# A change to a kernel

A Trainium2 kernel in raw Bass. Each change is traced through the code before it is run; then its result is given, and at the end why.

## The inputs

From the reference program:

~~~python
D_MODEL = 1024
BATCH = 1
SEQ = 256
DEPTH = 2
N_META = 16
BLOCK = 128
N_PAD = BLOCK - N_META
FOX_HEADS = 8
FOX_HEAD_DIM = D_MODEL // 16
FOX_WIDTH = FOX_HEADS * FOX_HEAD_DIM
GLA_HEADS = 4
GLA_WIDTH = D_MODEL // 2
GLA_DV = GLA_WIDTH // GLA_HEADS
GLA_DK = GLA_DV // 2
GLA_KWIDTH = GLA_HEADS * GLA_DK
GLA_GATE_RANK = 16
GLA_GATE_TEMP = 16.0
D_FF = ((8 * D_MODEL // 3 + 127) // 128) * 128
RMS_EPS = 1e-6
SPLIT_SIZES = (FOX_WIDTH, FOX_WIDTH, FOX_WIDTH, FOX_HEADS, GLA_KWIDTH, GLA_KWIDTH, GLA_WIDTH, GLA_GATE_RANK, GLA_WIDTH, D_MODEL, D_MODEL)
N_IN = 3 * FOX_WIDTH + FOX_HEADS + 2 * GLA_KWIDTH + 2 * GLA_WIDTH + GLA_GATE_RANK + 2 * D_MODEL
N_A_LAYERS = DEPTH // 2
N_B_LAYERS = DEPTH - N_A_LAYERS
MEM_TOKENS = 256
D_FF_2 = 2816
HEAD_DIM = 64
MEM_HEADS = 4
MEM_WIDTH = MEM_HEADS * HEAD_DIM
MLSTM_HEADS = 4
MLSTM_HEAD_DIM = 192
MLSTM_WIDTH = MLSTM_HEADS * MLSTM_HEAD_DIM
MLSTM_CHUNK = 128
CONV_WIDTH = 4
HEADS_PER_GROUP = 4
NUM_BUCKETS = 32
def setup_inputs(seed=0):
    out = dict(first_inputs(seed))
    for name, value in second_inputs(seed + 1).items():
        if name != "x":
            out[name + "_2"] = value
    return out
def setup_inputs(seed=0):
    import zlib
    import numpy as np
    out = dict(_drawn_inputs(seed))
    spreads = {}
    factors = {'g_gla_out': 2.799,
     'g_pre_ffn2': 3.656,
     'g_post_ffn2': 5.236,
     'ffn1_norm_2': 8.0,
     'ffn2_norm_2': 8.0,
     'mix_norm_2': 7.617,
     'mem_norm_2': 8.0,
     'mem_q_norm_2': 8.0,
     'mem_k_norm_2': 8.0,
     'a_h_norm_2': 41.966,
     'b_q_norm_2': 42.457,
     'kv_norm_2': 33.094,
     'kv_k_norm_2': 37.492,
     'rel_bias_2': 50.829}
    for name, (base, spread) in spreads.items():
        noise = np.random.default_rng([zlib.crc32(name.encode()), seed]).standard_normal(out[name].shape)
        drawn = base * np.exp(spread * noise) if base else spread * noise
        out[name] = __import__('jax').numpy.asarray(drawn.astype(out[name].dtype))
    for name, factor in factors.items():
        out[name] = (out[name] * factor).astype(out[name].dtype)
    return out
~~~

## The kernel

This version passes the check below. Parts that the changes do not touch are left out, as marked.

~~~python
import math
from contextlib import ExitStack
import numpy as np
import concourse.bass as bass
from concourse import mybir
F32 = mybir.dt.float32
F32R = mybir.dt.float32r
ALU = mybir.AluOpType
ACT = mybir.ActivationFunctionType
AX_X = mybir.AxisListType.X
P = 128
D = 1024
KD = D // P
SEQ = 256
N_META = 16
T1 = N_META + SEQ
# ... lines 17 to 20 left out
NEG = -1e30
RING = 7
# ... lines 23 to 28 stand in the diff
FOX_W = FOX_HEADS * HD
GLA_HEADS, GLA_DK, GLA_DV = 4, 64, 128
# ... lines 31 to 39 left out
DIL_HEADS = 4
# ... lines 41 to 108 left out
B_HEAD = [("bq", 0, s) for s in (0, 2, 4, 1)]
B_ORDER = [("bq", 0, 3), ("bq", 0, 5), ("mkv", 1, 0), ("bq", 0, 6), ("mkv", 1, 1), ("bq", 0, 7), ("mkv", 1, 2), ("mkv", 1, 3)]
B_NORMS = (B_HEAD + B_ORDER)[0:10]
B_GROUPS = [(0, (0, 1, 2)), (12, (3, 4, 5)), (None, (6,)), (24, (7,)), (None, (8,)), (28, (9,))]
B_GROUP_AT, B_GROUP_STEP = (2, 4, 5, 6, 7, 8), (1, 4, 5, 6, 7, 8)
B_UNIT_STEP, B_MEM_STEP, B_TURN_STEP = 3, 10, 10
B_IDLE, B_EARLY = 4, 4
B_ROW_AT = (4, 6, 8)
B_BANK = (0, 2, 3, 6, 1, 4, 5, 7)
# ... lines 118 to 149 left out
    for L in range(DEPTH):
# ... lines 151 to 192 left out
        self.first, self.banks = 0, 2
def weave(main, sides, count):
    count.step = 0
    for _ in main:
        count.step += 1
        for g in sides:
            next(g, None)
    for g in sides:
        for _ in g:
            for o in sides:
                if o is not g:
                    next(o, None)
# ... lines 205 to 217 left out
def program(nc, IN, out):
    ctx = ExitStack()
    sems = {}
    def S(name):
        if name not in sems:
            sems[name] = ctx.enter_context(nc.semaphore(name))
        return sems[name]
    E, A, V, G, Y = nc.tensor, nc.scalar, nc.vector, nc.gpsimd, nc.sync
    plan = weights(IN)
    UNITS = len(plan)
    AT = {key: u for u, (key, *_) in enumerate(plan)}
# ... lines 229 to 246 left out
    stat_a, stat_b, cols_a = fixed.take("stat_a", 8), fixed.take("stat_b", 8), fixed.take("cols_a", 8)
# ... lines 248 to 278 left out
    T = SEQ
# ... lines 280 to 282 left out
    k_sh = keep.take("k_sh", 6, T)
# ... lines 284 to 318 left out
    b_q = mb.take("b_q", 8, T)
    hd = mb.pair("hd", 6, T)
    b_km = mb.take("b_km", 2, T)
    b_vm = mb.take("b_vm", 2, 256)
    SSb = [mb.take(f"ssb{i}", 3 * T) for i in range(2)]
    PPb = [mb.take(f"ppb{i}", 3 * T) for i in range(3)]
    masks = CONST_AT["causal"][0]
    PTb = [mb.take(f"ptb{i}", 3 * T) for i in range(2)] + [cst[:, masks:masks + 3 * T]]
    dgb = [mb.take(f"dgb{i}", P) for i in range(2)]
# ... lines 328 to 341 left out
    bank = [ctx.enter_context(nc.psum_tensor(f"bank{i}", [P, 512], F32)) for i in range(8)]
    def C(name):
        a, w = CONST_AT[name]
        return cst[:, a:a + w]
# ... lines 346 to 357 left out
    def slab(t, u):
        _, _, rows, a, w = plan[u]
        return t[0:rows, u % RING, 0:a * w].rearrange("p (a b) -> p a b", a=a)
    def flat(t, u):
        _, _, rows, a, w = plan[u]
# ... lines 363 to 371 left out
        L, g = (i, 3) if kind == "m" else (i // 2, 1 + 4 * (i % 2))
# ... lines 373 to 396 left out
    MEM_UNITS = [(pair, i, t0, n, 2 * pair + hh, hh) for pair in range(2) for i, (t0, n) in enumerate(TOK_TILES2) for hh in range(2)]
    MEM_N = len(MEM_UNITS)
    B_UNITS_N = 2 * DIL_HEADS
# ... lines 400 to 402 left out
    def query_scale(at, pair, tile, hh):
        c0 = at + 4 * pair + 2 * tile + hh
        return rq[:, c0:c0 + 1]
# ... lines 406 to 414 stand in the diff
        pair, i, hh = n // 4, n // 2 % 2, n % 2
        return pair, i, hh, TOK_TILES2[i][0], TOK_TILES2[i][0] + P
    def mem_pair(m):
        return m // 2, m % 2, TOK_TILES2[m % 2][0]
    def b_raw(n):
        name, _, s = B_NORMS[n]
        return b_q[:, s, :] if name == "bq" else b_km[:, s, :]
    def sync_program():
# ... lines 423 to 427 left out
        for u, (key, pieces, rows, a, w) in enumerate(plan):
# ... lines 429 to 431 left out
            if u >= RING:
                Y.wait_ge(S("used"), u - RING + 1)
# ... lines 434 to 441 left out
    def gpsimd_program():
# ... lines 443 to 466 left out
        for L in range(DEPTH):
            u = AT["d", 2 * L, NF - 1]
            G.wait_ge(S("used"), u + 1)
# ... lines 470 to 479 left out
            ones = C("ones")[0:1, :].unsqueeze(1).broadcast_to([1, FOX_HEADS // 2, T1])
            for odd, r in ((0, 64), (1, 0)):
                for dst, row in ((qa, r + 1), (ka, r)):
                    G.dma_start(dst[row:row + 1, odd::2, :], ones).then_inc(S("aug"), 16)
# ... lines 484 to 489 left out
        G.wait_ge(S("used"), u + 1)
        G.dma_start(ms, IN["mem_2"][0].rearrange("(t p) d -> p t d", p=P)).then_inc(S("mem_in"), 16)
        u = AT["d", 4, NF - 1]
        G.wait_ge(S("used"), u + 1)
# ... lines 494 to 500 left out
        G.wait_ge(S("used"), u + 1)
# ... lines 502 to 509 left out
    def tensor_program():
# ... lines 511 to 518 stand in the diff
            E.wait_ge(lo_ready[u % RING], u // RING + 1)
            for k in K:
                mm(out_, w(k, 1), x(k, 0), False, False)
            for k in K:
                m = mm(out_, w(k, 0), x(k, 1), False, last and k == K[-1])
            return m
        def xin(cols):
            return lambda k, part: (xh, xl)[part][:, k, cols[0]:cols[1]]
        def slab_cols(u, c0, w):
            return lambda k, part: slab((whi, wlo)[part], u)[:, k, c0:c0 + w]
        def stat(cols, b, after=None):
# ... lines 530 to 544 left out
        def head(slabs, x, fill, stat_at=None):
            n = x(0, 0).shape[1]
            def low(k):
                E.wait_ge(S("xlo"), KD * fill + k + 1)
                for b, M, u in slabs:
                    m = mm(bank[b][0:M, 0:n], slab(whi, u)[:, k, 0:M], x(k, 1), False, k == KD - 1)
                    if k == KD - 1:
                        m.then_inc(S("used"), 1)
# ... lines 553 to 573 left out
        def next_bank():
            i = c.proj - c.first
            if c.banks == MIX_FIRST:
                before = [j for j in range(i) if MIX_BANKS[j] == MIX_BANKS[i]]
                if before:
                    E.wait_ge(S("evac"), c.first + before[-1] + 1)
# ... lines 580 to 585 left out
        def project(key, x, M=P):
# ... lines 587 to 589 left out
            products(bank[b][0:M, 0:n], u, slab_cols(u, 0, M), x).then_inc(S("used"), 1)
# ... lines 591 to 633 left out
        def ffn(F):
# ... lines 635 to 645 left out
            for j in range(J, NF):
# ... lines 647 to 673 left out
                if F == 7 and j in RES_AT:
# ... lines 675 to 679 left out
                    for k in range(4):
                        t0, d0 = N_META + q // 2 * P, 4 * (q % 2)
# ... lines 682 to 756 left out
        def mixer1(L):
            x, xq = xin(cols1), xin(out_cols1[L])
            q0, q1 = out_cols1[L]
            def main():
# ... lines 761 to 781 left out
            def gla():
# ... lines 783 to 834 left out
                for h in H:
# ... lines 836 to 849 left out
                    mm(bank[4][:, 0:T1], C("mean128"), (xa, ybuf[:, 5:7, :])[h % 2][:, 1, :], True, True).then_inc(S("go_ms"), 1)
                    yield
            tv0 = c.tv
            def fox():
# ... lines 854 to 857 left out
                for i in range(FOX_N + 3):
                    if i < FOX_N:
                        pair, tl, t0, n, h, hh, W = units[i]
# ... lines 861 to 863 left out
                        mm(bank[2][:, 0:W], qa[:, h, t0:t0 + P], ka[:, h, 0:W], True, True).then_inc(S("fox_s"), 1)
                    if 0 <= i - 2 < FOX_N:
                        pair, tl, t0, n, h, hh, W = units[i - 2]
# ... lines 867 to 875 left out
                    if 0 <= i - 3 < FOX_N:
                        pair, tl, t0, n, h, hh, W = units[i - 3]
# ... lines 878 to 883 left out
                        for st, (s0, ns) in enumerate(key_tiles(W)):
                            m = mm(bank[6][:, t0:t0 + n], fox_v(pair, st)[:, HD * hh:HD * hh + P],
                                   ybuf_pt[(i - 3) % 2][:, st * P:st * P + n], hh == 0 and st == 0, hh == 1 and s0 + ns == W)
                        m.then_inc(S("fox_pv"), 1)
                    yield
            weave(main(), [gla(), fox()], c)
            for s in range(4):
                for name in MIX_OUT[L]:
                    u, o = AT[name, L, s], ofp if name == "fo" else ogp
                    for q in range(2):
# ... lines 894 to 896 left out
                        elif s == q == 0 and name == "fo":
                            E.wait_ge(S("fox_o"), 4 * L + 4)
# ... lines 899 to 908 stand in the diff
                E.wait_ge(S("m_free"), KD * L + 6 + d % 2 + 1)
                products(bank[d][:, 0:out_cols[1] - out_cols[0]], u, slab_cols(u, 0, P), xin(out_cols)).then_inc(S("used"), 1)
        def mixer2a():
            x = xin(cols2)
            xm = lambda k, part: a_mp[part][:, k, :]
            tv0, hn0, out0 = c.tv, c.hn, c.out
            taken = lambda key: c.first + A_TAKEN[key] + 1
            def main():
# ... lines 917 to 928 left out
                for n, k in enumerate(A_CELL_ROWS):
# ... lines 930 to 945 left out
                    for d, u in enumerate(us):
                        m = mm(bank[A_BANK[d]][:, 0:T], slab(whi, u)[:, k, :], cellp[1][:, k, :], False, n == KD - 1)
                        if n == KD - 1:
                            m.then_inc(S("used"), 1)
                    yield
            def turns():
                for n, key in enumerate(A_VALUES):
                    while c.step < A_STEP[key] + 1:
                        yield
                    E.wait_ge(S("evac"), taken(key))
                    if c.tv > 0:
                        E.wait_ge(S("tv_c"), c.tv)
                    turn_values([vz[:, 0, :], vz[:, 1, :]], n % 2, TOK_TILES2, 6)
                    yield
            def norms():
                for n, key in enumerate(A_NORMS):
                    while c.step < A_STEP[key] + 2:
                        yield
                    E.wait_ge(S("hn_sq"), hn0 + n + 1)
                    if n > 1:
                        E.wait_ge(S("hn_rs"), hn0 + n - 1)
                    if c.mub > 0:
                        E.wait_ge(S("a_w"), 2 * c.mub)
                    if key[0] == "aq":
                        for tile in range(2):
                            m = mm(bank[A_NORM_BANK[n]][:, 2 * tile:2 * tile + 2], hsq[:, n % 2, tile * P:tile * P + P], C("mean64")[:, HALVES], True, True)
                    else:
                        m = mm(bank[A_NORM_BANK[n]][:, 0:T], C("mean64"), hsq[:, n % 2, :], True, True)
                        c.out += 1
                    m.then_inc(S("hn_ms"), 1)
                    c.hn += 1
                    yield
# ... lines 978 to 1029 left out
            def memory():
                for m, step in enumerate(A_MEM_AT):
                    pair, tl, t0 = mem_pair(m)
# ... lines 1033 to 1039 left out
                    for hh in range(2):
                        mm(bank[2][:, hh * T:hh * T + T], a_qm[:, pair, t0:t0 + P], a_km[:, 2 * pair + hh, :], True, True).then_inc(S("mem_s"), 1)
# ... lines 1042 to 1052 left out
                    if tl == 0:
                        E.wait_ge(S("tv_c"), tv0 + 1 + A_VALUES.index(("mkv", 2 + pair)))
# ... lines 1055 to 1062 left out
            xo = lambda k, part: cellp[part][:, k, :]
            for d in range(A_EARLY, KD):
                u = AT["awo", 0, d]
                products(bank[A_BANK[d]][:, 0:T], u, slab_cols(u, 0, P), xo).then_inc(S("used"), 1)
        def shared_kv():
# ... lines 1068 to 1070 left out
            def main():
                head_projects(keys[0:HEAD], x, FILL["kv"])
                yield
                for key in keys[HEAD:]:
                    project(key, x)
                    yield
                yield
            def norms():
                while c.step < 2:
                    yield
                for i in range(6):
                    E.wait_ge(S("hn_sq"), c.hn + 1)
                    E.wait_ge(S("hn_rs"), c.hn - 1)
                    mm(bank[6 + i % 2][:, 0:T], C("mean64"), ksq[:, i, :], True, True).then_inc(S("hn_ms"), 1)
                    c.hn += 1
                    c.out += 1
                    yield
            def turns():
                for i, step in enumerate(KV_TURN):
                    while c.step < step:
                        yield
                    E.wait_ge(S("evac"), c.first + KV_ORDER.index(6 + i) + 1)
                    if c.tv > 0:
                        E.wait_ge(S("tv_c"), c.tv)
                    turn_values(kzb, i % 2, TOK_TILES2, 5)
                    yield
            weave(main(), [norms(), turns()], c)
        def mixer2b():
            x = xin(cols2)
            xm = lambda k, part: b_mp[part][:, k, :]
            xo = lambda k, part: hd[part][:, k, :] if k < 6 else b_hm[part][:, k - 6, :]
            hn0, tv0, out0 = c.hn, c.tv, c.out
            def main():
                head_projects(B_HEAD, x, FILL["b"])
                yield
                for i, key in enumerate(B_ORDER, HEAD):
                    if key[0] == "mkv":
                        E.wait_ge(S("mp_lo"), 2 * KD)
                    if i >= HEAD + 2:
                        E.wait_ge(S("evac"), c.proj - 1)
# ... lines 1111 to 1122 stand in the diff
            def norms():
                for q, (at, members) in enumerate(B_GROUPS):
                    while c.step < B_GROUP_AT[q]:
                        yield
                    E.wait_ge(S("hn_sq"), hn0 + members[-1] + 1)
                    if q == 0:
                        E.wait_ge(S("evac"), c.first + 1)
                    else:
                        E.wait_ge(S("hn_rs"), hn0 + q)
                    if at is None:
                        m = mm(bank[7][:, 0:T], C("mean64"), bsq[:, members[0] % 6, :], True, True)
                    else:
                        for j, n in enumerate(members):
                            for tile in range(2):
                                m = mm(bank[7][:, 4 * j + 2 * tile:4 * j + 2 * tile + 2], bsq[:, n % 6, tile * P:tile * P + P], C("mean64")[:, HALVES], True, True)
                    m.then_inc(S("hn_ms"), 1)
            def turns():
                for s in range(2):
                    while c.step < B_TURN_STEP + s:
                        yield
                    E.wait_ge(S("evac"), c.first + 10 + s + 1)
                    E.wait_ge(S("hn_rs"), hn0 + len(B_GROUPS))
                    E.wait_ge(S("tv_c"), c.tv)
                    turn_values([b_vz[:, 0, :], b_vz[:, 1, :]], s, TOK_TILES2, 7)
            def scores(b):
                pair, i, groups = B_BATCHES[b]
                t0 = TOK_TILES2[i][0]
                W = t0 + P
                E.wait_ge(S("evac"), c.first + (3, 6)[pair])
# ... lines 1152 to 1160 stand in the diff
                for n in range(B_UNITS_N + 3):
                    while c.step < B_UNIT_STEP + n:
# ... lines 1163 to 1168 stand in the diff
                        E.wait_ge(S("b_c"), n - 2)
# ... lines 1170 to 1175 stand in the diff
                                    m = mm(b_outs(g)[half_rows(hh), t0:t0 + P], v_sh[:, k, v:v + HD],
# ... lines 1177 to 1191 stand in the diff
                        yield
                    m, odd = i // 2, i % 2
                    if not odd and m < MEM_PAIRS:
# ... lines 1195 to 1201 stand in the diff
                            R = half_rows(hh)
# ... lines 1203 to 1211 stand in the diff
                                ins = mm(bank[1][:, hh * T + st * P:hh * T + st * P + P], b_pp[(m - 1) % 2][:, hh, st * P:st * P + P], dgm[hh], True, True)
                        ins.then_inc(S("mem_t"), 1)
                    if odd and m > 0:
                        pair, tl, t0 = mem_pair(m - 1)
# ... lines 1216 to 1218 left out
                        elif tl == 0:
                            E.wait_ge(S("mem_o"), 2 + pair)
                        for st in range(2):
                            for hh in range(2):
                                v = (2 * pair + hh) * HD
                                ins = mm(bank[7][half_rows(hh), t0:t0 + P], b_vm[:, st, v:v + HD], b_pt[(m - 1) % 2][:, hh, st * P:st * P + P], st == 0, st == 1)
                                if st == 1:
                                    ins.then_inc(S("mem_pv"), 1)
            weave(main(), [norms(), turns(), dilated(), memory()], c)
            E.wait_ge(S("mem_o"), 4)
# ... lines 1229 to 1235 stand in the diff
        E.wait_ge(S("par0"), 16)
        E.transpose(bank[0][0:P, 0:16], g1[0:16, :], ident[0:16, 0:16]).then_inc(S("gain_t"), 1)
        turn_rows()
        E.wait_ge(S("gains"), 1)
        for L in range(DEPTH):
# ... lines 1241 to 1253 left out
    def scalar_program():
# ... lines 1255 to 1265 left out
        def hi_until(n):
            while c.hi < min(n, UNITS):
                u = c.hi
                A.wait_ge(full[u % RING], full_at[u])
                if u >= RING:
                    A.wait_ge(S("used"), u - RING + 1)
                A.activation(flat(whi, u), flat(wraw, u), ACT.Copy).then_inc(S("hi"), 1)
# ... lines 1273 to 1275 left out
        def squares(src, n, ready, part=range(KD)):
# ... lines 1277 to 1297 left out
        def in_squares(name, cols, part=range(KD)):
            squares(lambda k: hT[:, k, cols[0]:cols[1]], cols[1] - cols[0], lambda k: wait_h(A, H_OF_FILL[name], k), part)
        def fill_high(name, cols, k):
            wait_h(A, H_OF_FILL[name], k)
            dst = b_mp[0][:, k, :] if name == "kv" else xh[:, k, cols[0]:cols[1]]
            A.activation(dst, hT[:, k, cols[0]:cols[1]], ACT.Copy, scale=fill_gain(name)(k)).then_inc(S("xhi"), 1)
# ... lines 1304 to 1406 left out
        def mixer1(L):
            q0, q1 = out_cols1[L]
            def main():
# ... lines 1410 to 1567 left out
        def mixer2a():
# ... lines 1569 to 1587 left out
            def main():
# ... lines 1589 to 1616 left out
            def turns():
                for key in A_VALUES:
                    while c.step < A_STEP[key] + 1:
                        yield
                    name, s = key
                    if name == "av":
                        turned([a_v[:, i, s * P:s * P + P] for i in range(2)], TOK_TILES2, 6)
                    else:
                        turned([a_vm[:, 3 * HD * (2 * i + s - 2):3 * HD * (2 * i + s - 2) + 4 * HD].rearrange("p (b c) -> p b c", c=P)[:, :, 0:HD]
                                for i in range(2)], TOK_TILES2, 6, True)
                    yield
            def norms():
                for n, key in enumerate(A_NORMS):
                    while c.step < A_STEP[key] + 2:
                        yield
                    A.wait_ge(S("hn_ms"), hn0 + n + 1)
                    if key[0] == "aq":
                        rsqrt(rq[:, 24 + 4 * key[1]:28 + 4 * key[1]], bank[A_NORM_BANK[n]][:, 0:4], "hn_rsq")
                    else:
                        rsqrt(hsq[:, n % 2, :], bank[A_NORM_BANK[n]][:, 0:T], "hn_rsq")
                    c.hn += 1
                    yield
# ... lines 1639 to 1646 left out
            def silus():
                for h in range(ML_HEADS):
# ... lines 1649 to 1653 left out
                    R = slice(r0, r0 + n)
# ... lines 1655 to 1690 left out
            def memory():
                for m, step in enumerate(A_MEM_AT):
                    pair, tl, t0 = mem_pair(m)
# ... lines 1694 to 1719 left out
        def shared_kv():
            def square(s):
                A.wait_ge(S("evac"), c.first + KV_ORDER.index(s) + 1)
                A.activation(ksq[:, s, :], kraw[:, s, :], ACT.Square).then_inc(S("hn_sq"), 1)
            def main():
                c.first = c.proj
                in_squares("kv", cols2)
                hi_until(AT["kv", 0, 0] + HEAD + 1)
                stat(cols2, 7)
                for s in range(HEAD):
                    square(s)
                yield
                for i, s in enumerate(KV_ORDER[HEAD:]):
                    ahead(("kv", 0, s))
                    if s < 6:
                        square(s)
                    fill_high("f6", cols2, i)
                    yield
                yield
            def norms():
                while c.step < 2:
                    yield
                for i in range(6):
                    A.wait_ge(S("hn_ms"), c.hn + 1)
                    rsqrt(ksq[:, i, :], bank[6 + i % 2][:, 0:T], "hn_rsq")
                    c.hn += 1
                    yield
            def turns():
                for s, step in enumerate(KV_TURN):
                    while c.step < step:
                        yield
                    turned([v_sh[:, i, s * P:s * P + P] for i in range(2)], TOK_TILES2, 5)
                    yield
# ... lines 1753 to 1756 left out
        def mixer2b():
            hn0 = c.hn
            def square(n):
                A.wait_ge(S("evac"), c.first + n + 1)
                A.activation(bsq[:, n % 6, :], b_raw(n), ACT.Square).then_inc(S("hn_sq"), 1)
            def main():
# ... lines 1763 to 1781 left out
            def norms():
                for q, (at, members) in enumerate(B_GROUPS):
                    while c.step < B_GROUP_STEP[q]:
                        yield
                    A.wait_ge(S("hn_ms"), hn0 + q + 1)
                    if at is None:
                        rsqrt(bsq[:, members[0] % 6, :], bank[7][:, 0:T], "hn_rsq")
                    else:
                        rsqrt(rq[:, at:at + 4 * len(members)], bank[7][:, 0:4 * len(members)], "hn_rsq")
            def turns():
                for s in range(2):
# ... lines 1793 to 1799 stand in the diff
                    for e in B_SCALES[n]:
                        z = e % 2
                        A.wait_ge(S("b_r"), e + 1)
# ... lines 1803 to 1818 stand in the diff
                        if e >= 3:
                            A.wait_ge(S("b_t"), e - 2)
# ... lines 1821 to 1834 stand in the diff
                        yield
                    m, odd = i // 2, i % 2
                    stats = (stat_b, cols_a)
                    if odd and m < MEM_PAIRS:
# ... lines 1839 to 1841 left out
                        for hh in range(2):
                            ins = A.activation(dgm[hh], ident, ACT.Copy, scale=stats[m % 2][:, 6 + hh:7 + hh])
                        ins.then_inc(S("mem_d"), 1)
                    if not odd and m > 0:
# ... lines 1846 to 1848 left out
                        A.activation(b_pt[(m - 1) % 2], bank[1].rearrange("p (a t) -> p a t", a=2), ACT.Copy).then_inc(S("mem_c"), 1)
                    if not odd and m < MEM_PAIRS:
                        A.wait_ge(S("mem_nm"), MEM_PAIRS + m + 1)
                        if m == 0:
                            A.wait_ge(S("used"), AT["mkv", 1, 3] + 1)
                        elif m >= 2:
                            A.wait_ge(S("mem_t"), MEM_PAIRS + m - 1)
                        exp_ln()
                        for hh in range(2):
                            pair, tl, t0 = mem_pair(m)
                            A.activation(b_pp[m % 2][:, hh, :], bank[4 + hh][:, 0:T], ACT.Exp, bias=stats[m % 2][:, 2 + hh:3 + hh], scale=query_scale(24, pair, tl, hh),
                                         accum_out=stats[m % 2][:, 4 + hh:5 + hh]).then_inc(S("mem_e"), 1)
                    if odd and m > 0:
                        pair, tl, t0 = mem_pair(m - 1)
                        if tl == 1:
                            A.wait_ge(S("mem_pv"), MEM_N + 2 * m)
                            A.activation(b_hm[0][:, pair, :], bank[7][:, 0:T], ACT.Copy).then_inc(S("mem_oh"), 1)
            def squares_of():
                for i in range(HEAD, len(B_NORMS)):
# ... lines 1868 to 1874 stand in the diff
                if d > 0:
                    fill_high("f7", cols2, d - 1)
# ... lines 1877 to 1888 left out
        for L in range(DEPTH):
# ... lines 1890 to 1899 left out
    def vector_program():
# ... lines 1901 to 1968 left out
        def to_lo(dst, src, hi, ready, n):
            V.wait_ge(S(ready), n)
            return V.tensor_tensor(dst, src, hi.bitcast(F32), ALU.subtract)
# ... lines 1972 to 2088 left out
                        V.tensor_tensor(zb[i % 2][:, 0:w], b[:, 0:w], scaled, ALU.mult).then_inc(S("evac"), 1)
                    else:
                        V.tensor_copy(zb[i % 2][:, 0:w], b[:, 0:w]).then_inc(S("evac"), 1)
# ... lines 2092 to 2108 left out
                V.tensor_tensor(rst2[0:GATE_RANK, :], b[0:GATE_RANK, 0:T1], rst[0:GATE_RANK, :], ALU.mult).then_inc(S("evac"), 1)
                b = took(("gq", L, 0))
                V.scalar_tensor_tensor(gq[:, 0, :], b[:, 0:T1], GLA_DK ** -0.5, rst, ALU.mult, ALU.mult).then_inc(S("evac"), 1)
                b = took(("gq", L, 1))
                V.scalar_tensor_tensor(gq[:, 1, :], b[:, 0:T1], GLA_DK ** -0.5, rst, ALU.mult, ALU.mult).then_inc(S("evac"), 1)
                for q in range(2):
                    b = took(("gk", L, q))
                    V.tensor_tensor(gk[:, q, :], b[:, 0:T1], rst, ALU.mult).then_inc(S("evac"), 1)
# ... lines 2117 to 2127 left out
                    V.scalar_tensor_tensor(dst[64:128, 2 * s + 1, a0:a1], b[64:128, 0:a1 - a0], scale, rst[64:128, a0:a1], ALU.mult, ALU.mult).then_inc(S("evac"), 1)
# ... lines 2129 to 2141 left out
                        own(V.tensor_tensor_scan(cum, C("ones")[H8, :], cum, 0.0, ALU.mult, ALU.add))
# ... lines 2143 to 2148 left out
                            own(V.tensor_tensor_scan(z, C("ones"), z, 0.0, ALU.mult, ALU.add))
# ... lines 2150 to 2155 left out
                    V.tensor_tensor(gr[:, i, q0:q1], b[:, 0:q1 - q0], rst[:, q0:q1], ALU.mult).then_inc(S("evac"), 1)
# ... lines 2157 to 2162 left out
                    V.tensor_tensor(smh[:, i, q0:q1], b[:, 0:q1 - q0], rst[:, q0:q1], ALU.mult).then_inc(S("evac"), 1)
# ... lines 2164 to 2329 left out
        def mixer2a():
# ... lines 2331 to 2370 left out
                V.tensor_tensor(cf, b[32:36, 0:T], rst[H4, N_META:T1], ALU.mult).then_inc(S("evac"), 1)
# ... lines 2372 to 2412 left out
                own(V.tensor_tensor_scan(cf, C("ones")[H4, 0:T], cf, 0.0, ALU.mult, ALU.add))
# ... lines 2414 to 2417 left out
                own(V.tensor_tensor_scan(mu, C("ones")[H4, 0:T], ci, 0.0, ALU.mult, ALU.max))
# ... lines 2419 to 2439 left out
            def norms():
                for n, key in enumerate(A_NORMS):
# ... lines 2442 to 2448 left out
                    else:
                        rsqrt(hsq[:, n % 2, :], bank[A_NORM_BANK[n]][:, 0:T], "hn_rs")
                        V.wait_ge(S("hn_rs"), hn0 + n + 1)
                        for hh in range(2):
                            R = slice(64 * hh, 64 * hh + 64)
# ... lines 2454 to 2458 left out
            def cells():
                for h in range(ML_HEADS):
# ... lines 2461 to 2489 left out
                    for q, (i, r0, n) in enumerate(A_PIECES[h]):
                        R = slice(r0, r0 + n)
                        ins = V.scalar_tensor_tensor(cell[i][R], bank[3][R, q * T:q * T + T], gain3[R, i:i + 1], tmp[R, 1, :], ALU.mult, ALU.mult)
                    ins.then_inc(S("a_cn"), 1)
            def memory():
                for m, step in enumerate(A_MEM_AT):
                    pair, tl, t0 = mem_pair(m)
# ... lines 2497 to 2529 left out
        def shared_kv():
# ... lines 2531 to 2533 left out
                V.tensor_tensor(kraw[:, s, :], b[:, 0:T], rs, ALU.mult).then_inc(S("evac"), 1)
            def main():
# ... lines 2536 to 2550 left out
                        V.tensor_tensor(kzb[s % 2], b[:, 0:T], rs, ALU.mult).then_inc(S("evac"), 1)
# ... lines 2552 to 2554 left out
            def norms():
                while c.step < 3:
                    yield
                for i in range(6):
                    V.wait_ge(S("hn_rsq"), c.hn + 1)
                    V.wait_ge(S("evac"), c.first + KV_ORDER.index(i) + 1)
                    rsqrt(ksq[:, i, :], bank[6 + i % 2][:, 0:T], "hn_rs")
                    V.wait_ge(S("hn_rs"), c.hn + 1)
                    V.scalar_tensor_tensor(k_sh[:, i, :], kraw[:, i, :], gain2[:, 77:78], ksq[:, i, :], ALU.mult, ALU.mult).then_inc(S("hn_out"), 1)
                    c.hn += 1
                    yield
# ... lines 2566 to 2569 left out
        def mixer2b():
            hn0 = c.hn
            rs = rst[:, N_META:T1]
            def take(i):
                name, _, s = key = (B_HEAD + B_ORDER)[i]
                V.wait_ge(S("used"), AT[key] + 1)
# ... lines 2576 to 2585 left out
            def main():
# ... lines 2587 to 2605 left out
            def norms():
                for q, (at, members) in enumerate(B_GROUPS):
                    while c.step < B_GROUP_STEP[q]:
                        yield
                    V.wait_ge(S("hn_rsq"), hn0 + q + 1)
                    if at is None:
                        n = members[0]
                        rsqrt(bsq[:, n % 6, :], bank[7][:, 0:T], "hn_rs")
                        V.wait_ge(S("hn_rs"), hn0 + q + 1)
                        V.wait_ge(S("evac"), c.first + n + 1)
                        V.scalar_tensor_tensor(b_raw(n), b_raw(n), gain2[:, 75:76], bsq[:, n % 6, :], ALU.mult, ALU.mult).then_inc(S("hn_out"), 1)
                    else:
                        rsqrt(rq[:, at:at + 4 * len(members)], bank[7][:, 0:4 * len(members)], "hn_rs")
                        V.wait_ge(S("hn_rs"), hn0 + q + 1)
            def add_bias(b):
                pair, i, groups = B_BATCHES[b]
                W = TOK_TILES2[i][0] + P
                if b == 0:
                    V.wait_ge(S("bias_in"), 16 * 12)
                V.wait_ge(S("b_s"), 2 * b + 2)
                V.wait_ge(S("hn_rs"), hn0 + pair + 1)
# ... lines 2627 to 2633 stand in the diff
            def greatest(hh, W, added):
                mx, nm = (stat_a[:, 4 * hh + y:4 * hh + y + 1] for y in range(2))
                V.wait_ge(S("b_sb"), added)
# ... lines 2637 to 2668 stand in the diff
                        yield
                    m, odd = i // 2, i % 2
                    stats = (stat_b, cols_a)[m % 2]
                    if odd and m < MEM_PAIRS:
                        V.wait_ge(S("mem_e"), MEM_N + 2 * m + 2)
                        V.reciprocal(stats[:, 6:8], stats[:, 4:6]).then_inc(S("mem_r"), 1)
# ... lines 2675 to 2682 left out
                        V.scalar_tensor_tensor(stats[:, 2:4], stats[:, 0:2], -1.0, rq[:, c0:c0 + 2], ALU.mult, ALU.mult).then_inc(S("mem_nm"), 1)
                    if odd and m > 0:
# ... lines 2685 to 2691 stand in the diff
                    lo_until(AT["g", 7, 0] + HEAD)
                add_out(d, ("bo", 0, d), "f7", B_BANK)
# ... lines 2694 to 2707 left out
        for L in range(DEPTH):
# ... lines 2709 to 2744 left out
~~~

## The check

Each version is built for the chip and then run in the instruction-level simulator with its race detector on. The run must end, and the outputs must be finite and agree with the reference within bounds. A version can fail by a data race, a semaphore race, a deadlock, NaN or inf, wrong values, a read of memory that it has not written, or a refusal by the build. The simulator fills memory that was never written with NaN and refuses most reads of bytes that still belong to an earlier tile. The race detector takes semaphore waits and drains, with what follows from them, as order. Queue order serves between TensorE's matmuls and transposes, except in the row-tile case below; on another engine it does not order a compute instruction's write after an earlier compute instruction's read, whatever the distance. It also counts as data races, when nothing orders them, two engines on one PSUM bank and 32-partition quadrant, reads included; two matmuls from different row tiles of one tiling mode into one bank and quadrant; and two Pool instructions in which different Q7 cores both read or both write the same 16 partitions, the cores being counted from each operand's start partition. A wait on an engine's compute instruction covers its earlier compute instructions. Most reads of SBUF or PSUM bytes last written under another tensor's name are refused, padding included.

## Change 1, to the kernel above

~~~diff
--- before.py
+++ after.py
@@ -23,6 +23,7 @@
 SLOT = 1024
 LEAD = 4
 AWAKE = 8
+MIX_AWAKE = (0, 6)
 HEAD = 4
 TAIL = 3
 FOX_HEADS, HD = 8, 64
@@ -406,9 +407,12 @@
     HALVES = slice(63, 65)
     def half_rows(hh):
         return slice(64 * hh, 64 * hh + 64)
-    B_BATCHES = [(0, 0, range(3)), (0, 1, range(2)), (0, 1, range(2, 3)), (1, 0, range(3)), (1, 1, range(2)), (1, 1, range(2, 3))]
-    B_BATCH_STEP = (0, 2, 3, 4, 6, 7)
-    B_SCALES = [(), (0,), (1,), (), (2, 3), (4,), (5,), (), (6, 7), (), ()]
+    B_BATCHES = [(0, 0, range(3)), (0, 1, range(2)), (0, 1, range(2, 3)), (1, 0, range(3)), (1, 1, range(3))]
+    B_BATCH_STEP = (0, 2, 3, 4, 6)
+    B_SCALES = [(), (0,), (1,), (), (2, 3), (4,), (5,), (6,), (7,), (), ()]
+    B_PAIR_DONE = (6, 10)
+    def b_score(hh, j, W):
+        return bank[hh][:, j * W:j * W + W] if j * W < 512 else bank[HEAD + hh][:, 0:W]
     def b_outs(g):
         return (bank[3][:, 0:T], bank[3][:, T:2 * T], bank[6][:, T:2 * T])[g]
     def b_unit(n):
@@ -511,8 +515,7 @@
         c = Count()
         def mm(out_, lhsT, rhs, first, last):
             return E.matmul(out_, lhsT, rhs, start=first, stop=last, skip_group_check=True)
-        def products(out_, u, w, x, n_k=KD, first=True, last=True, k0=0):
-            K = range(k0, k0 + n_k)
+        def products(out_, u, w, x, K=range(KD), first=True, last=True):
             E.wait_ge(S("hi"), u + 1)
             for k in K:
                 mm(out_, w(k, 0), x(k, 0), first and k == K[0], False)
@@ -899,10 +902,12 @@
                         elif s == q == 0:
                             E.wait_ge(S("evac"), c.proj)
                             E.wait_ge(S("go_out"), 4 * L + 4)
-                        m = products(bank[b][:, 0:q1 - q0], u, slab_cols(u, q * P, P), lambda k, part: o[part][:, k, q0:q1], n_k=4)
+                        m = products(bank[b][:, 0:q1 - q0], u, slab_cols(u, q * P, P), lambda k, part: o[part][:, k, q0:q1], range(4))
                         m.then_inc(S("used") if q == 1 else S("m_half"), 1)
             out_cols = out_cols1[L]
             E.wait_ge(S("m_free"), KD * L + 6)
+            for _ in range(MIX_AWAKE[L]):
+                mm(bank[0][:, 0:SEQ], C("mean1024"), C("ones")[:, 0:SEQ], True, True)
             head([(d, P, AT["wo", L, d]) for d in range(HEAD)], xin(out_cols), FILL[f"y{L}"])
             for d in range(HEAD, KD):
                 u = AT["wo", L, d]
@@ -1111,12 +1116,17 @@
                     c.proj += 1
                     products(b_bank(i)[:, 0:T], AT[key], slab_cols(AT[key], 0, P), xm if key[0] == "mkv" else x).then_inc(S("used"), 1)
                     yield
-                for _ in range(B_IDLE):
+                for z in range(B_IDLE):
+                    if z == B_IDLE - 1:
+                        E.wait_ge(S("b_sb"), 2 * len(B_BATCHES))
+                        E.wait_ge(S("b_out"), 3)
+                        u = AT["bo", 0, 0]
+                        products(bank[B_BANK[0]][:, 0:T], u, slab_cols(u, 0, P), xo, (0, 2, 4), last=False)
                     yield
                 E.wait_ge(S("b_out"), 6)
                 for d in range(B_EARLY):
                     u = AT["bo", 0, d]
-                    products(bank[B_BANK[d]][:, 0:T], u, slab_cols(u, 0, P), xo, n_k=6, last=False)
+                    products(bank[B_BANK[d]][:, 0:T], u, slab_cols(u, 0, P), xo, (1, 3, 5) if d == 0 else range(6), first=d > 0, last=False)
                     yield
                 yield
                 yield
@@ -1152,9 +1162,11 @@
                 if b > 0:
                     E.wait_ge(S("b_sb"), 2 * b)
                 for j, g in enumerate(groups):
+                    if j * W >= 512:
+                        E.wait_ge(S("evac"), c.first + 12)
                     for hh in range(2):
                         R = half_rows(hh)
-                        m = mm(bank[hh][:, j * W:j * W + W], b_q[R, 2 * g + pair, t0:t0 + P], k_sh[R, 2 * g + pair, 0:W], True, True)
+                        m = mm(b_score(hh, j, W), b_q[R, 2 * g + pair, t0:t0 + P], k_sh[R, 2 * g + pair, 0:W], True, True)
                         if g == groups[-1]:
                             m.then_inc(S("b_s"), 1)
             def dilated():
@@ -1163,6 +1175,17 @@
                         yield
                     if n in B_BATCH_STEP:
                         scores(B_BATCH_STEP.index(n))
+                    if 0 <= n - 2 < B_UNITS_N:
+                        i = b_unit(n - 2)[1]
+                        E.wait_ge(S("b_d"), n - 1)
+                        if n - 2 > 0:
+                            E.wait_ge(S("b_c"), n - 2)
+                        if n - 2 == 6:
+                            E.wait_ge(S("b_out"), 2)
+                        for q in range(3 * (i + 1)):
+                            o = bank[2][:, q * P:q * P + P] if q < 4 else bank[6][:, (q - 4) * P:(q - 3) * P]
+                            m = mm(o, PPb[(n - 2) % 3][:, q * P:q * P + P], dgb[(n - 2) % 2], True, True)
+                        m.then_inc(S("b_t"), 1)
                     if 0 <= n - 3 < B_UNITS_N and n % 2 == 0:
                         pair, i, _, t0, W = b_unit(n - 3)
                         ns = i + 1
@@ -1170,6 +1193,8 @@
                         if pair == 1 and i == 0:
                             E.wait_ge(S("b_out"), 3)
                         for g in range(3):
+                            if g == 2 and n - 2 in (2, 6):
+                                E.wait_ge(S("b_c"), n - 1)
                             for k in range(ns):
                                 for hh in range(2):
                                     v = (4 * g + 2 * pair + hh) * HD
@@ -1177,15 +1202,6 @@
                                            PTb[(n - 4 + hh) % 3][:, (g * ns + k) * P:(g * ns + k) * P + P], k == 0, k == ns - 1)
                                     if g == 2 and k == ns - 1:
                                         m.then_inc(S("b_pv"), 1)
-                    if 0 <= n - 2 < B_UNITS_N:
-                        i = b_unit(n - 2)[1]
-                        E.wait_ge(S("b_d"), n - 1)
-                        if n - 2 > 0:
-                            E.wait_ge(S("b_c"), n - 2)
-                        for q in range(3 * (i + 1)):
-                            o = bank[2][:, q * P:q * P + P] if q < 4 else bank[6][:, (q - 4) * P:(q - 3) * P]
-                            m = mm(o, PPb[(n - 2) % 3][:, q * P:q * P + P], dgb[(n - 2) % 2], True, True)
-                        m.then_inc(S("b_t"), 1)
             def memory():
                 for i in range(2 * MEM_PAIRS + 2):
                     while c.step < B_MEM_STEP + i:
@@ -1195,7 +1211,7 @@
                         pair, tl, t0 = mem_pair(m)
                         E.wait_ge(S("hn_out"), out0 + 1 + pair)
                         if m == 0:
-                            E.wait_ge(S("evac"), c.first + 12)
+                            E.wait_ge(S("b_sb"), 2 * len(B_BATCHES))
                         else:
                             E.wait_ge(S("mem_e"), MEM_N + 2 * m)
                         for hh in range(2):
@@ -1203,9 +1219,7 @@
                             mm(bank[4 + hh][:, 0:T], b_q[R, 6 + pair, t0:t0 + P], b_km[R, pair, :], True, True).then_inc(S("mem_s"), 1)
                     if not odd and m > 0:
                         E.wait_ge(S("mem_d"), m)
-                        if m == 1:
-                            E.wait_ge(S("b_sb"), 2 * len(B_BATCHES))
-                        else:
+                        if m > 1:
                             E.wait_ge(S("mem_c"), MEM_PAIRS + m - 1)
                         for hh in range(2):
                             for st in range(2):
@@ -1229,7 +1243,7 @@
             for d in range(KD):
                 u = AT["bo", 0, d]
                 if d < B_EARLY:
-                    products(bank[B_BANK[d]][:, 0:T], u, slab_cols(u, 0, P), xo, n_k=2, first=False, k0=6).then_inc(S("used"), 1)
+                    products(bank[B_BANK[d]][:, 0:T], u, slab_cols(u, 0, P), xo, (6, 7), first=False).then_inc(S("used"), 1)
                 else:
                     products(bank[B_BANK[d]][:, 0:T], u, slab_cols(u, 0, P), xo).then_inc(S("used"), 1)
         E.wait_ge(S("in"), 64)
@@ -1793,7 +1807,7 @@
                     while c.step < B_TURN_STEP + s:
                         yield
                     turned([b_vm[:, i, s * P:s * P + P] for i in range(2)], TOK_TILES2, 7)
-            def dilated():
+            def scales():
                 for n in range(B_UNITS_N + 3):
                     while c.step < B_UNIT_STEP + n:
                         yield
@@ -1803,16 +1817,28 @@
                         if e >= 2:
                             A.wait_ge(S("b_t"), e - 1)
                         A.activation(dgb[z], C("flip"), ACT.Copy, scale=stat_a[:, 4 * z + 3:4 * z + 4]).then_inc(S("b_d"), 1)
+            def output(pair, g):
+                if g == 1:
+                    A.wait_ge(S("b_out"), 3 * pair + 1)
+                A.activation(hd[0][:, 2 * g + pair, :], b_outs(g), ACT.Copy).then_inc(S("b_oh"), 1)
+            def dilated():
+                for n in range(B_UNITS_N + 3):
+                    while c.step < B_UNIT_STEP + n:
+                        yield
                     if 0 <= n - 2 < B_UNITS_N:
                         pt, cut = PTb[(n - 2) % 3], 3 * P * (b_unit(n - 2)[1] + 1)
                         A.wait_ge(S("b_t"), n - 1)
                         if n >= 5:
-                            A.wait_ge(S("b_pv"), n - 3 - n % 2)
+                            A.wait_ge(S("b_pv"), n - 4)
                         ins = A.activation(pt[:, 0:min(cut, 4 * P)], bank[2][:, 0:min(cut, 4 * P)], ACT.Copy)
                         if cut > 4 * P:
                             ins = A.activation(pt[:, 4 * P:cut], bank[6][:, 0:cut - 4 * P], ACT.Copy)
                         ins.then_inc(S("b_c"), 1)
-                    exps = () if n >= B_UNITS_N or n % 4 == 2 else (n - 1, n) if n % 4 == 3 else (n,)
+                    if n in B_PAIR_DONE:
+                        A.wait_ge(S("b_pv"), n - 2)
+                        for g in (0, 2):
+                            output(B_PAIR_DONE.index(n), g)
+                    exps = () if n >= B_UNITS_N or n == 2 else (2, 3) if n == 3 else (n,)
                     for e in exps:
                         z, W = e % 2, b_unit(e)[4]
                         A.wait_ge(S("b_nm"), e + 1)
@@ -1821,14 +1847,8 @@
                         exp_ln()
                         A.activation(PPb[e % 3][:, 0:3 * W], SSb[z][:, 0:3 * W], ACT.Exp, bias=stat_a[:, 4 * z + 1:4 * z + 2],
                                      accum_out=stat_a[:, 4 * z + 2:4 * z + 3]).then_inc(S("b_e"), 1)
-                    if 0 <= n - 3 < B_UNITS_N:
-                        pair, i, hh = b_unit(n - 3)[0:3]
-                        if i == 1 and hh == 1:
-                            A.wait_ge(S("b_pv"), n - 2)
-                            for g in (0, 2, 1):
-                                if g == 1:
-                                    A.wait_ge(S("b_out"), 3 * pair + 1)
-                                A.activation(hd[0][:, 2 * g + pair, :], b_outs(g), ACT.Copy).then_inc(S("b_oh"), 1)
+                    if n in B_PAIR_DONE:
+                        output(B_PAIR_DONE.index(n), 1)
             def memory():
                 for i in range(2 * MEM_PAIRS + 2):
                     while c.step < B_MEM_STEP + i:
@@ -1868,7 +1888,7 @@
                     while c.step < i - 2:
                         yield
                     square(i)
-            weave(main(), [norms(), squares_of(), turns(), dilated(), memory()], c)
+            weave(main(), [scales(), squares_of(), norms(), turns(), dilated(), memory()], c)
             c.proj += 12
             for d in range(KD):
                 ahead(("bo", 0, d))
@@ -2627,7 +2647,7 @@
                 for hh in range(2):
                     h = 2 * pair + hh
                     for j, g in enumerate(groups):
-                        ins = V.scalar_tensor_tensor(SSb[hh][:, g * W:g * W + W], bank[hh][:, j * W:j * W + W], query_scale(12 * pair, g, i, hh),
+                        ins = V.scalar_tensor_tensor(SSb[hh][:, g * W:g * W + W], b_score(hh, j, W), query_scale(12 * pair, g, i, hh),
                                                      bias[:, 4 * g + h, T - W:T], ALU.mult, ALU.add)
                     ins.then_inc(S("b_sb"), 1)
                     yield hh
@@ -2637,32 +2657,45 @@
                 own(V.reduce_max(mx, SSb[hh][:, 0:3 * W], AX_X))
                 wait_own()
                 V.tensor_scalar(nm, mx, -1.0, None, ALU.mult).then_inc(S("b_nm"), 1)
+            def scales():
+                for n in range(B_UNITS_N + 3):
+                    while c.step < B_UNIT_STEP + n:
+                        yield
+                    for e in B_SCALES[n]:
+                        z = e % 2
+                        V.wait_ge(S("b_e"), e + 1)
+                        V.reciprocal(stat_a[:, 4 * z + 3:4 * z + 4], stat_a[:, 4 * z + 2:4 * z + 3]).then_inc(S("b_r"), 1)
+            def output(pair, j, g):
+                s = 2 * g + pair
+                to_lo(hd[1][:, s, :], b_outs(g), hd[0][:, s, :], "b_oh", 3 * pair + j + 1).then_inc(S("b_out"), 1)
             def dilated():
                 adding = None
                 for n in range(B_UNITS_N + 3):
                     while c.step < B_UNIT_STEP + n:
                         yield
-                    for e in B_SCALES[n]:
-                        z = e % 2
-                        V.wait_ge(S("b_e"), e + 1)
-                        V.reciprocal(stat_a[:, 4 * z + 3:4 * z + 4], stat_a[:, 4 * z + 2:4 * z + 3]).then_inc(S("b_r"), 1)
                     if n in B_BATCH_STEP:
                         b = B_BATCH_STEP.index(n)
                         adding = add_bias(b)
                         if n % 4 == 0:
                             greatest(next(adding), P, 2 * b + 1)
+                        elif n < HEAD:
+                            for hh in adding:
+                                if n == 3:
+                                    greatest(hh, T, 2 * b + hh + 1)
                         else:
-                            for hh in adding:
-                                if n % 4 == 3:
-                                    greatest(hh, T, 2 * b + hh + 1)
+                            greatest(next(adding), T, 2 * b + 1)
+                            next(adding)
+                    elif n == B_UNITS_N - 1:
+                        greatest(1, T, 2 * b + 2)
+                        output(0, 2, 1)
                     elif n < B_UNITS_N:
                         greatest(next(adding), P, 2 * b + 2)
-                    if 0 <= n - 3 < B_UNITS_N:
-                        pair, i, hh = b_unit(n - 3)[0:3]
-                        if i == 1 and hh == 1:
-                            for j, g in enumerate((0, 2, 1)):
-                                s = 2 * g + pair
-                                to_lo(hd[1][:, s, :], b_outs(g), hd[0][:, s, :], "b_oh", 3 * pair + j + 1).then_inc(S("b_out"), 1)
+                    if n in B_PAIR_DONE:
+                        pair = B_PAIR_DONE.index(n)
+                        for j, g in enumerate((0, 2)):
+                            output(pair, j, g)
+                        if pair == 1:
+                            output(1, 2, 1)
             def memory():
                 for i in range(2 * MEM_PAIRS + 2):
                     while c.step < B_MEM_STEP + i:
@@ -2685,7 +2718,7 @@
                         pair, tl, t0 = mem_pair(m - 1)
                         if tl == 1:
                             to_lo(b_hm[1][:, pair, :], bank[7][:, 0:T], b_hm[0][:, pair, :], "mem_oh", 2 + pair + 1).then_inc(S("mem_o"), 1)
-            weave(main(), [norms(), dilated(), memory()], c)
+            weave(main(), [scales(), norms(), dilated(), memory()], c)
             for d in range(KD):
                 ahead(("bo", 0, d))
                 if d == KD - 1:
~~~

### Trace

1. Hunks in order.
 - Constants: `MIX_AWAKE=(0,6)`; `B_BATCHES` shrinks to five, the last being (1,1,range(3)); `B_SCALES` moves units 6 and 7 to n=7 and n=8; `B_PAIR_DONE=(6,10)`; `b_score` adds banks 4/5.
 - `products` takes `K`; mixer1's call that had `n_k=4` passes `range(4)`; six warming matmuls go to bank 0 for L=1.
 - mixer2b tensor main: a partial `bo` 0 (k 0,2,4) in bank 0 at the last idle step, then (1,3,5).
 - Tensor scores: third group waits `evac` first+12. Transposes move ahead of PV, with new waits on `b_out` 2 and `b_c` n-1.
 - Tensor memory: m=0 waits `b_sb` 10, m=1 drops that wait.
 - Scalar: `scales` split off and first, `b_pv` wait is n-4, outputs 0 and 2 come before the exp and output 1 after, squares before norms.
 - Vector: `b_score` read, `scales` first, `greatest` redistributed, output g=1 of pair 0 moved to n=7.

2. `products` callers. Does `K[0]`/`K[-1]` work for every K? Ranges and tuples both index. (6,7) with `first=False` adds onto the open sum and closes with last. Printed callers using `n_k` or `k0` are all converted; the unprinted ones cannot be examined.

3. Warming matmuls. `E.wait_ge(S("m_free"), KD * L + 6)` stands before them, and the following `head` writes bank 0 from the same point. Banks from 4 up wait for m_free 7 or 8, so six frees cover the head's banks. `C("ones")` is broadcast to T1=272 columns elsewhere and used on all partitions in the scans, so 256 columns exist. Each warm matmul is start/stop, and the head's own start overwrites. Tensor order serves between them.

4. Score batch 4, W=256, n=6 (step 9). j=0,1 fill bank hh columns 0:512; j=2 gives 512, so bank 4+hh columns 0:256. Each fits one bank. Could a projection still be unread there? `E.wait_ge(S("evac"), c.first + 12)` covers all twelve evacuations. Rows: hh=0 uses row tile 0 into banks 0 and 4, hh=1 uses the other into banks 1 and 5, so no mixed tile shares a bank.

5. Can that wait deadlock? Projection 11 is issued by tensor main at step 9 (head at 1, i=4 at 2, i=11 at 9), before the sides. Vector must evacuate it before its own step-9 `add_bias(4)`, which waits `b_s` 10. Vector main is left out. If its take(i) is at step i-2, as the printed square(i) steps and group steps suggest, main comes before the sides and the wait is met. The printed lines give no sign of a lag, but this rests on unprinted placement.

6. Vector softmax sequence.
 - n=0: batch 0, b_sb 1, greatest unit 0. n=1: b_sb 2, unit 1.
 - n=2: batch 1 added both, b_sb 4. n=3: batch 2, b_sb 6, greatest units 2 and 3.
 - n=4,5: batch 3, b_sb 7 and 8, units 4 and 5.
 - n=6: `greatest(next(adding), T, 9)`, then `next(adding)` gives b_sb 10. n=7: `greatest(1, T, 10)`, b still 4. b_nm reaches 8 in unit order.

7. Is SSb overwritten while an exp reads? At n=6 vector scales first waits b_e 6 (unit 5), so SSb0 and SSb1 are both free. At n=4, b_e 4 is waited. At n=2, b_e 2. Batch 2 writes only group 2 columns before the exps of units 2 and 3. The nm column of unit 6 is rewritten after b_e 5, of unit 7 after b_e 6. Reciprocal e rewrites column 3 after b_e e+1, whose exp follows scalar's diagonal of unit e-2 in each case (e=4: scales at n=4 come before the exp). All close.

8. Cycle between scalar and vector scales? Vector at n=7 waits b_e 7, issued by scalar at n=6 after b_nm 7 (vector n=6). Scalar n=7 waits b_r 7, from vector n=7 scales. Vector n=8 waits b_e 8, from scalar n=7 after b_nm 8. Each wait points backward.

9. Diagonals and transposes. Unit 6 is transposed at n=8 needing b_d 7 (scalar n=7, itself needing b_t 5); unit 7 at n=9 needing b_d 8 (scalar n=8, needing b_t 6 from n=7). Unit 2 at n=4 needs b_d 3, scalar n=4. These are met.

10. Bank 6, transposes against PV and copies.
 - n=4: unit 2 transposed into bank 6 0:256, scalar copies it; PV g=2 of units 0,1 would write columns 256:512 of the same bank. `n - 2 in (2, 6)` makes it wait b_c 3. Scalar's n=4 copy needs only b_t 3, already issued.
 - n=5: unit 3 waits b_c 3.
 - n=6: unit 4 is i=0, bank 2 only; PV of units 2,3 waits b_c 4.
 - n=8: unit 6 writes bank 6; pair 0's output g=2 may be under read. `b_out` 2 covers g=0 and g=2 reads, the scalar one through b_oh. PV then waits b_out 3 and b_c 7.
 - n=9: unit 7 waits b_c 7. n=10: PV waits b_c 8, all copies.
 The start flags of transposes never fall between k=0 and k=1 of a PV sum, since they are in separate blocks of the tensor stream.

11. PTb reuse: unit n-2 replaces unit n-5, whose PV count is n-4. n=9 waits b_pv 5, issued by tensor n=8. That PV needs b_c 7 from scalar n=8, whose copy needs b_pv 4. No loop.

12. Output readers. Scalar g=0 (bank 3), g=2 (bank 6), then g=1 (bank 3) after `b_out` 3*pair+1. Vector g=0 waits b_oh 1, g=2 waits b_oh 2, g=1 waits b_oh 3. No shared bank at one time. At n=6 scalar's g=1 comes after exp 6, which waits b_nm 7; vector issues that before its outputs. At n=7 vector does greatest(1) first, then waits b_oh 3. Pair 1 at n=10 follows b_pv 8.

13. Partial `bo` 0 at step 13. `xo` k=0,2,4 is hd s=2g with pair 0, exactly the three outputs counted by b_out 3, met at vector n=7. Bank 0's score reads end by b_sb 10. Between this and (1,3,5) nothing printed writes bank 0: PV uses 3 and 6, memory 1, 4, 5 and 7. `first=d>0` keeps the sum for d=0. Its weights need `hi` and lo for bo 0 by step 13; the mains that convert them are left out.

14. Memory. Banks 4/5 are overwritten by m=0 at step 10 after b_sb 10, covering batch 4's reads there. Bank 1 for m=1 comes later in the tensor stream, so the dropped wait is implied by the m=0 wait.

15. Squares before norms on scalar. Square 6 (step 4) writes bsq[0], read by tensor group 0; scalar waited hn_ms hn0+1 at step 1. Square 9 (step 7) writes bsq[3], read by group 1; waited at step 4. Closed.

16. Nothing printed fails. The riskiest new access is group 2 of PV writing bank 6 beside the scalar copy of the transposes, closed by `E.wait_ge(S("b_c"), n - 1)`. What stays open is a deadlock through `evac` first+12 or an unconverted `bo` slab, both in unprinted mains. The forecast is a pass.

Verdict before the run: it passes the check (chance of passing: 82 in 100).

### Result

The version passed the check. It also gave the right result on a Trainium2 chip.

## Why change 1 passed

A near version failed with a data race:

~~~text
PsumBankConflict: PSUM bank conflict (core 0): Activation READ(bank6) and the earlier PE WRITE(bank6) both use PSUM bank 6, partitions 0-31, and nothing orders them: the earlier instruction is PE instruction #16068 and engine Activation is only synchronized with PE instructions through #16063.
Prior Instruction I-20324 :  PE Matmult out=[dt.float32@bank6_set+256:[[512, 64], [1, 128]]] in=[dt.float32@ptb0_150_set+256:[[768, 128], [1, 128]], dt.float32@v_sh_106_set+512:[[1536, 128], [1, 64]]] start_tensor_calc=True stop_tensor_calc=True tile_size=(128, 64) tile_position=(0, 0)  update:S[b_pv]++1
[cut]
~~~

From that version to this one:

~~~diff
--- before.py
+++ after.py
@@ -1181,4 +1181,6 @@
                         if n - 2 > 0:
                             E.wait_ge(S("b_c"), n - 2)
+                        if n - 2 == 6:
+                            E.wait_ge(S("b_out"), 2)
                         for q in range(3 * (i + 1)):
                             o = bank[2][:, q * P:q * P + P] if q < 4 else bank[6][:, (q - 4) * P:(q - 3) * P]
@@ -1192,4 +1194,6 @@
                             E.wait_ge(S("b_out"), 3)
                         for g in range(3):
+                            if g == 2 and n - 2 in (2, 6):
+                                E.wait_ge(S("b_c"), n - 1)
                             for k in range(ns):
                                 for hh in range(2):
@@ -1826,5 +1830,5 @@
                         A.wait_ge(S("b_t"), n - 1)
                         if n >= 5:
-                            A.wait_ge(S("b_pv"), n - 3 - n % 2)
+                            A.wait_ge(S("b_pv"), n - 4)
                         ins = A.activation(pt[:, 0:min(cut, 4 * P)], bank[2][:, 0:min(cut, 4 * P)], ACT.Copy)
                         if cut > 4 * P:
~~~

The easiest place to break is bank 6 at n=4 and n=8. The change issues the transposes before the PV block. Unit 2's transposes fill bank 6 columns 0:256 and raise `b_t` to 3. Scalar then copies `bank[6][:, 0:cut - 4 * P]`, while PV of units 0 and 1 writes g=2 into columns 256:384 of the same bank.

Disjoint columns do not help. The check's rule and the Trainium skill's PSUM page both forbid two engines on one bank and quadrant at once.

The near version's message names this pair. `ptb0` at +256, `v_sh` at +512 and start and stop together mean g=2, hh=0, pair 0, one key tile, so n=4. PE #16063 is unit 2's last transpose. Four matmuls for g=0 and g=1 follow, then #16068. Scalar had waited only for `b_t`.

Now `if g == 2 and n - 2 in (2, 6)` waits `b_c` 3 at n=4 and 7 at n=8, so the copy has ended. That wait needs the looser `b_pv` n-4. The old expression gives 5 at n=8, but `b_pv` 5 comes from the PV that waits `b_c` 7, which would be a cycle (not run). The value 4 still covers unit 3, whose `PTb` slot unit 6 reuses.

The trace in hindsight. The forecast was right. Step 10 decided it, naming the n=4 pair and the wait that closes it; step 11 closed the matching `PTb` reuse. Two details are wrong, and neither changes the outcome: step 10 says the n=4 PV would write columns 256:512, but with `t0` 0 it writes 256:384, as the message's +256 and width 128 show; step 1 says `B_SCALES` moves units 6 and 7, but only unit 6 moves (n=8 to n=7), and unit 7 was already at n=8. Step 10 credits `b_out` 2 for unit 6. The order also follows from `b_d` 7, which needs `b_r` 7, issued by Vector after its g=2 read, so that wait is not the only cover. Step 5 (where Vector evacuates projection 11) and step 13 (conversion of the `bo` 0 weights) rested on left-out mains. Step 2 left unprinted callers open, and step 3 assumed which banks six `m_free` counts release. The simulator pass settles these for the check, and the right chip result is separate evidence.

To carry over. When transposes are moved ahead of accumulating matmuls that share a PSUM bank, check that the matmuls wait for the other engine's copy of the transposes even at disjoint columns, and that this wait forms no cycle with the copy's own slot-reuse wait.
